# A change to a kernel

A Trainium2 kernel in raw Bass. Each change is traced through the code before it is run; then its result is given, and at the end why.

## The inputs

From the reference program:

~~~python
D_MODEL = 1024
BATCH = 1
SEQ = 1024
DEPTH = 1
DEC_BATCH = 8
DEC_SEQ = 8
PAST_LEN = 2048
PAGE_SIZE = 128
HEAD_DIM = 64
MIX_WIDTH = D_MODEL
RET_HEADS = MIX_WIDTH // 2 // HEAD_DIM
SWA_HEADS = MIX_WIDTH // 2 // HEAD_DIM
SWA_KV_HEADS = 2
SWA_GROUP = SWA_HEADS // SWA_KV_HEADS
WINDOW = 128
SWA_BLOCK = WINDOW
RET_CHUNK = 128
D_FF = ((8 * D_MODEL // 3 + 127) // 128) * 128
RET_W = RET_HEADS * HEAD_DIM
SWA_W = SWA_HEADS * HEAD_DIM
KV_W = SWA_KV_HEADS * HEAD_DIM
IN_COLS = 4 * RET_W + SWA_W + 2 * KV_W
LN_EPS = 1e-5
GN_EPS = 1e-5
DN_ALPHA = (2.0 * DEPTH) ** 0.25
DN_BETA = (8.0 * DEPTH) ** -0.25
kernel_name = "hymba_retention_swa_sink_macaron_deepnorm_step"
_drawn_inputs = setup_inputs
def setup_inputs(seed: int = 0) -> dict:
    key = jax.random.key(seed)
    ks = jax.random.split(key, 18)
    n = lambda i, shape: jax.random.normal(ks[i], shape, jnp.float32)
    return {
        "x_prompt": n(0, (BATCH, SEQ, D_MODEL)),
        "x_sample": n(1, (DEC_BATCH, DEC_SEQ, D_MODEL)),
        "state_ret": 0.5 * n(2, (DEPTH, DEC_BATCH, RET_HEADS, HEAD_DIM, HEAD_DIM)),
        "cache_swa_k": n(3, (DEPTH, DEC_BATCH, WINDOW, SWA_KV_HEADS, HEAD_DIM)),
        "cache_swa_v": n(4, (DEPTH, DEC_BATCH, WINDOW, SWA_KV_HEADS, HEAD_DIM)),
        "ln_gain": 1.0 + 0.02 * n(5, (DEPTH, 3, D_MODEL)),
        "ln_bias": 0.02 * n(6, (DEPTH, 3, D_MODEL)),
        "w_in": n(7, (DEPTH, D_MODEL, IN_COLS)) * D_MODEL ** -0.5,
        "ret_gn_w": 1.0 + 0.02 * n(8, (DEPTH, RET_W)),
        "swa_sinks": 0.5 * n(9, (DEPTH, SWA_HEADS)),
        "w_out": n(10, (DEPTH, MIX_WIDTH, D_MODEL)) * (MIX_WIDTH ** -0.5 * DN_BETA),
        "ffn1_gate": n(11, (DEPTH, D_MODEL, D_FF)) * D_MODEL ** -0.5,
        "ffn1_up": n(12, (DEPTH, D_MODEL, D_FF)) * D_MODEL ** -0.5,
        "ffn1_down": n(13, (DEPTH, D_FF, D_MODEL)) * (D_FF ** -0.5 * DN_BETA),
        "ffn2_gate": n(14, (DEPTH, D_MODEL, D_FF)) * D_MODEL ** -0.5,
        "ffn2_up": n(15, (DEPTH, D_MODEL, D_FF)) * D_MODEL ** -0.5,
        "ffn2_down": n(16, (DEPTH, D_FF, D_MODEL)) * (D_FF ** -0.5 * DN_BETA),
    }
def setup_inputs(seed=0):
    import zlib
    import numpy as np
    out = dict(_drawn_inputs(seed))
    spreads = {}
    factors = {'ret_gn_w': 8.0, 'swa_sinks': 7.676}
    for name, (base, spread) in spreads.items():
        noise = np.random.default_rng([zlib.crc32(name.encode()), seed]).standard_normal(out[name].shape)
        drawn = base * np.exp(spread * noise) if base else spread * noise
        out[name] = __import__('jax').numpy.asarray(drawn.astype(out[name].dtype))
    for name, factor in factors.items():
        out[name] = (out[name] * factor).astype(out[name].dtype)
    return out
~~~

## The kernel

This version passes the check below. Parts that the changes do not touch are left out, as marked.

~~~python
from contextlib import ExitStack
import numpy as np
import concourse.bass as bass
from concourse import mybir
F32 = mybir.dt.float32
F32R = mybir.dt.float32r
ACT = mybir.ActivationFunctionType
ALU = mybir.AluOpType
AX = mybir.AxisListType
P = 128
D_MODEL = 1024
D_FF = 2816
KT = D_MODEL // P
FT = D_FF // P
SEQ = 1024
DEC_BATCH, DEC_SEQ = 8, 8
DEC = DEC_BATCH * DEC_SEQ
TOK = SEQ + DEC
HEADS, HD = 8, 64
PAIRS = HEADS // 2
KVH = 2
GROUP = HEADS // KVH
WINDOW = 128
BLOCKS = SEQ // P
EPS = 1e-5
ALPHA = 2.0 ** 0.25
QSCALE = HD ** -0.5
MASKED = -1e30
CHUNKS = [(0, 362), (362, 726), (726, TOK)]
CW = max(b - a for a, b in CHUNKS)
RET, SWA = 0, 1
class Core:
    def __init__(self, nc, semaphore, psum):
        self.nc, self.semaphore, self.psum = nc, semaphore, psum
        self.banks = [psum[:, 512 * n:512 * n + 512] for n in range(8)]
class Stage:
    def __init__(self, sync=None, scalar=None, gpsimd=None, tensor=None, vector=None, sync_early=None,
                 sync_x=None, sync_small=None, gpsimd_second=None,
                 second_ready=None, outputs_stored=None, weights_split=None,
                 ready=None,
                 scalar_early=None, gpsimd_early=None, x_ready=None, acc_ready=None,
                 products_done=None, end=None, sync_rows=None, scale=None, wait_x=None, parts=0,
                 added=None, sync_second=None):
        self.sync, self.scalar, self.gpsimd, self.tensor, self.vector = sync, scalar, gpsimd, tensor, vector
        self.sync_x, self.sync_small = sync_x, sync_small
        self.gpsimd_second = gpsimd_second
        self.second_ready, self.outputs_stored = second_ready, outputs_stored
        self.weights_split, self.ready = weights_split, ready
        self.sync_early, self.scalar_early, self.gpsimd_early = sync_early, scalar_early, gpsimd_early
        self.x_ready, self.acc_ready, self.products_done, self.end = x_ready, acc_ready, products_done, end
        self.sync_rows, self.scale, self.wait_x, self.parts = sync_rows, scale, wait_x, parts
        self.added, self.sync_second = added, sync_second
class Layout:
    def __init__(self, nc, at):
        self.nc, self.at = nc, at
    def put(self, name, shape, dtype=F32):
        t = self.nc.alloc_sbuf_tensor_at(name, shape, dtype, offset=self.at)
        self.at += -(-int(np.prod(shape[1:])) * 4 // 32) * 32
        return t
    def put_raw_and_low(self, name, shape):
        at = self.at
        raw = self.put(name + "_raw", shape)
        self.at = at
        return raw, self.put(name + "_low", shape, F32R)
def three_passes(pe, out, weights, moving, first, last):
    (wh, wl), (xh, xl) = weights, moving
    pe.matmul(out, wh, xh, start=first, stop=False)
    pe.matmul(out, wh, xl, start=False, stop=False)
    return pe.matmul(out, wl, xh, start=False, stop=last)
def load_stage(core, x_in, x_tok_in, small_in, small, ones_head, eps, eps_twice, acc, xh, x_raw, xl):
    sem = lambda n: core.semaphore("load_" + n)
    parts = [(c, k0, k1) for c, cuts in ((0, (0, 2, 4, 6, 8)), (1, (0, 8)), (2, (0, 8))) for k0, k1 in zip(cuts, cuts[1:])]
    x_loaded = [sem(f"x_loaded{n}") for n in range(len(parts))]
    small_loaded, hi_done, lo_done, scaled, filled, rows_loaded = map(
        sem, ("small_loaded", "hi_done", "lo_done", "scaled", "filled", "rows_loaded"))
# ... lines 76 to 82 left out
    def sync_rows(sp):
        sp.dma_start(acc[:, 0:BLOCKS, :], x_tok_in[0:SEQ, :].rearrange("(t p) d -> p t d", p=P)).then_inc(rows_loaded, 16)
        sp.dma_start(acc[DEC:P, BLOCKS, :], x_tok_in[SEQ:TOK, :]).then_inc(rows_loaded, 16)
    def gpsimd(pool):
        pool.memset(ones_head[:, :], 0.0).then_inc(filled, 1)
        pool.memset(eps[:, :], EPS).then_inc(filled, 1)
        pool.memset(eps_twice[:, :], 4 * EPS).then_inc(filled, 1)
# ... lines 90 to 94 left out
    def scalar(act, n):
# ... lines 96 to 98 left out
        act.activation(xh[:, k0:k1, a:b], x_raw[:, k0:k1, a:b], ACT.Copy).then_inc(hi_done, 1)
    def vector(dve):
        for n, (c, k0, k1) in enumerate(parts):
            a, b = CHUNKS[c]
            dve.wait_ge(hi_done, n + 1)
            dve.tensor_tensor(xl[:, k0:k1, a:b], x_raw[:, k0:k1, a:b], xh[:, k0:k1, a:b].bitcast(F32),
                              ALU.subtract).then_inc(lo_done, 1)
    def scale(dve):
        dve.wait_ge(rows_loaded, 32)
        dve.tensor_scalar(acc[:, 0:BLOCKS, :], acc[:, 0:BLOCKS, :], 2 * ALPHA, None, ALU.mult).then_inc(scaled, 1)
        dve.tensor_scalar(acc[DEC:P, BLOCKS, :], acc[DEC:P, BLOCKS, :], 2 * ALPHA, None, ALU.mult).then_inc(scaled, 1)
# ... lines 110 to 113 left out
    return Stage(sync_x=sync_x, sync_small=sync_small, sync_rows=sync_rows, gpsimd=gpsimd, scalar=scalar,
                 vector=vector, scale=scale, wait_x=wait_x, parts=len(parts), acc_ready=(scaled, 2))
class FfnBuffers:
    def __init__(self, tag, even, odd, work):
        self.hi, self.raw, self.low = [], [], []
        for s, place in enumerate((even, odd)):
            self.hi.append([place.put(f"{tag}w_hi{s}{j}", [P, KT, P], F32R) for j in range(3)])
            pairs = [place.put_raw_and_low(f"{tag}w{s}{j}", [P, KT, P]) for j in range(3)]
            self.raw.append([raw for raw, _ in pairs])
            self.low.append([low for _, low in pairs])
        self.h_hi = [work.put(f"{tag}h_hi{s}", [P, TOK], F32R) for s in range(2)]
        self.h_lo = [work.put(f"{tag}h_lo{s}", [P, TOK], F32R) for s in range(2)]
        self.silu = work.put(tag + "silu", [P, 3, CW])
        self.h_full = work.put(tag + "h_full", [P, 3, CW])
def ffn_stage(core, tag, buffers, w_in, acc, xh, xl, wait_x, acc_ready, norm, room=None, banks_free=None,
              first_norm=None):
    w_hi, w_raw, w_lo = buffers.hi, buffers.raw, buffers.low
    h_hi, h_lo, silu, h_full = buffers.h_hi, buffers.h_lo, buffers.silu, buffers.h_full
    GATE, UP, DOWN = range(3)
    NC_ = len(CHUNKS)
    DOWNS = 2 * TOKEN_TILES
    sem = lambda n: core.semaphore(tag + n)
    gate_ps, up_ps, down_ps = core.banks[0:4:2], core.banks[1:4:2], core.banks[4:8]
    staged = [sem(f"staged{j}") for j in range(3)]
# ... lines 138 to 143 left out
    down_done, down_free = sem("down_done"), sem("down_free")
    A, B = FT - 2, FT - 1
# ... lines 146 to 163 left out
    def load(sp, f, s, j):
        src = w_in[f, :, j, :] if isinstance(f, int) else w_in[bass.ds(f, 1), :, j, :].rearrange("a p n -> (a p) n")
        sp.dma_start(flat(w_raw[s][j]), src).then_inc(staged[j], 16)
# ... lines 167 to 169 left out
    def sync(sp):
# ... lines 171 to 177 left out
        def next_weights(f, s):
            sp.wait_ge(down_done, DOWNS * (f - 1))
# ... lines 180 to 190 left out
        sp.wait_ge(down_done, DOWNS * (B - 1))
        load(sp, B, 1, DOWN)
    def round_part(act, f, s, j):
        act.wait_ge(staged[j], 16 * f + 16)
        act.activation(flat(w_hi[s][j]), flat(w_raw[s][j]), ACT.Copy).then_inc(down_hi if j == DOWN else gu_hi, 1)
# ... lines 196 to 256 left out
    def split(pool, f, s, j):
        done, rounded, n = (down_split, down_hi, f + 1) if j == DOWN else (gu_split, gu_hi, 2 * f + j + 1)
        pool.wait_ge(rounded, n)
        pool.tensor_tensor(flat(w_lo[s][j]), flat(w_raw[s][j]), flat(w_hi[s][j]).bitcast(F32),
                           ALU.subtract).then_inc(done, 1)
# ... lines 262 to 277 left out
    def tensor(pe):
# ... lines 279 to 296 left out
        def down(f, s):
            pe.wait_ge(down_split, f + 1)
            for t in range(TOKEN_TILES):
# ... lines 300 to 306 left out
                for half in range(2):
                    n, d = 2 * t + half, slice(512 * half, 512 * half + 512)
                    pe.wait_ge(down_free, DOWNS * f + n + 1 + DOWNS - 4)
# ... lines 310 to 313 left out
                    pe.matmul(out, h_hi[s][:, u], lo, start=False, stop=True).then_inc(down_done, 1)
        def last_down(t):
            if t in (0, 2, 5):
                c = chunk_of_tile(t)
                pe.wait_ge(h_lo_done, max(number(A, c), number(B, c)) + 1)
# ... lines 319 to 321 left out
            for half in range(2):
                n, d = 2 * t + half, slice(512 * half, 512 * half + 512)
                pe.wait_ge(down_free, DOWNS * (A + 1) + n + 1 - 4)
# ... lines 325 to 330 left out
                mm.then_inc(down_done, 1)
# ... lines 332 to 345 left out
        gate_up(A, 0, 0)
        down(A - 1, 1)
        gate_up(A, 0, 1)
# ... lines 349 to 352 left out
        gate_up(A, 0, 2)
# ... lines 354 to 367 left out
    def vector(dve):
        def h_chunk(f, s, c):
# ... lines 370 to 375 left out
            dve.tensor_tensor(h_full[:, at, 0:b - a], up_ps[pair_of(f, s, c)][:, 0:b - a],
                              silu[:, at, 0:b - a], ALU.mult).then_inc(pair_free, 1)
        def split_h(f, s, c):
            a, b = CHUNKS[c]
            dve.wait_ge(h_hi_done, number(f, c) + 1)
            dve.tensor_tensor(h_lo[s][:, a:b], h_full[:, buffer_of(f, s, c), 0:b - a],
                              h_hi[s][:, a:b].bitcast(F32), ALU.subtract).then_inc(h_lo_done, 1)
        def h_and_split(f, s, c):
            h_chunk(f, s, c)
            split_h(f, s, c)
        def rows_of(t):
            return slice(DEC, P) if t == BLOCKS else slice(0, P)
        def add_part(f, s, n):
            t, d, r = n // 2, slice(512 * (n % 2), 512 * (n % 2) + 512), rows_of(n // 2)
            dve.wait_ge(down_free, DOWNS * f + n + 1)
            dve.wait_ge(down_done, DOWNS * f + n + 1)
            dve.tensor_tensor(acc[r, t, d], down_ps[(n + 2 * s) % 4][r, :], acc[r, t, d], ALU.add).then_inc(down_free, 1)
        def add_down(f, s, ns=range(DOWNS)):
# ... lines 394 to 401 stand in the diff
            h_and_split(f, s, 0)
            h_and_split(f, s, 1)
            h_chunk(f, s, 2)
            add_down(f - 1, 1 - s, range(3))
            split_h(f, s, 2)
# ... lines 407 to 417 stand in the diff
            first_norm.low(dve, TOKEN_TILES - 1)
        h_and_split(0, 0, 1)
        h_and_split(0, 0, 2)
        dve.wait_ge(*acc_ready)
        dve.sem_inc(down_free, DOWNS)
        tiles(dve, step)
        h_and_split(A, 0, 0)
        add_down(A - 1, 1)
        h_and_split(A, 0, 1)
        h_and_split(B, 1, 0)
        h_and_split(B, 1, 1)
        norm_tile(0)
# ... lines 430 to 449 stand in the diff
                 sync=sync, scalar=scalar, gpsimd=gpsimd, tensor=tensor, vector=vector,
# ... lines 451 to 464 stand in the diff
            self.x_ready = self.lo_done
        if rescale is not None:
            self.rescaled = sem("rescaled")
            self.acc_ready = (self.rescaled, TOKEN_TILES)
        if keep is not None or y_out is not None:
            self.stored = sem("stored")
    def tile(self, t):
        return self.acc[self.part(t), t, :]
    def part(self, t):
        return slice(DEC, P) if t == BLOCKS else slice(0, P)
# ... lines 475 to 508 stand in the diff
        r = self.part(t)
        pe.wait_ge(self.affine, t + 1)
        if t:
            pe.wait_ge(self.lo_done, t)
        w = DEC if t == BLOCKS else P
        for k in range(KT):
            mm = pe.transpose(self.turn_ps[:, P * k:P * k + w], self.acc[r, t, P * k:P * k + P], self.ident[r, r])
        mm.then_inc(self.turned, 1)
    def turned_tile(self, t):
        return self.turn_ps[:, :].rearrange("p (k n) -> p k n", k=KT)[:, :, 0:DEC if t == BLOCKS else P]
    def high(self, act, t):
        if self.xh is None:
            return
        a, b = tile_tokens(t)
        act.wait_ge(self.turned, t + 1)
        act.activation(self.xh[:, :, a:b], self.turned_tile(t), ACT.Copy).then_inc(self.hi_done, 1)
    def low(self, dve, t):
        if self.xh is None:
            return
        a, b = tile_tokens(t)
        dve.wait_ge(self.hi_done, t + 1)
        dve.tensor_tensor(self.xl[:, :, a:b], self.turned_tile(t), self.xh[:, :, a:b].bitcast(F32),
                          ALU.subtract).then_inc(self.lo_done, 1)
        if self.scale is not None:
            dve.wait_ge(self.turned, t + 1)
            dve.tensor_scalar(self.tile(t), self.tile(t), self.scale, None, ALU.mult).then_inc(self.rescaled, 1)
    def keep(self, sp, t):
        sp.wait_ge(self.affine, t + 1)
        sp.dma_start(self.kept_at[t, self.part(t), :], self.tile(t)).then_inc(self.stored, 16)
    def store(self, sp):
        for t in range(TOKEN_TILES):
            a, b = tile_tokens(t)
            sp.wait_ge(self.affine, t + 1)
            sp.dma_start(self.y_out[a:b, :], self.tile(t)).then_inc(self.stored, 16)
        sp.wait_ge(self.stored, 16 * TOKEN_TILES)
TOKEN_TILES = BLOCKS + 1
TILES_OF_CHUNK = (3, 6, TOKEN_TILES)
def project_tile(pe, out, w_hi, w_lo, xh, xl, a, b):
    for k in range(KT):
        d = slice(P * k, P * k + P)
        mm = three_passes(pe, out[:, 0:b - a], (w_hi[:, d], w_lo[:, d]), (xh[:, k, a:b], xl[:, k, a:b]),
# ... lines 550 to 554 left out
def retention_projection_stage(core, at, first_at, w_in, w_small, xh, xl, ident, q_t, k_t, gate_t, k_tok, v_tok,
# ... lines 556 to 558 left out
    m = Layout(core.nc, at)
    k_turn = m.put(tag + "k_turn", [P, TOK])
    v_turn = m.put(tag + "v_turn", [P, TOK])
    first = Layout(core.nc, first_at)
    w_hi, w_raw, w_lo = [], [], []
    for j, place in enumerate((first, first, m, m)):
        w_hi.append(place.put(f"{tag}w_hi{j}", [P, D_MODEL], F32R))
        raw, low = place.put_raw_and_low(f"{tag}w{j}", [P, D_MODEL])
        w_raw.append(raw)
        w_lo.append(low)
        if j == 0:
            tables_at = first.at
    Q, K, V, GATE = range(4)
    TILES = 4 * PAIRS
    FIRST = [(c, j) for c in range(len(CHUNKS)) for j in range(4)]
    sem = lambda n: core.semaphore(tag + n)
    proj_ps, turn_ps = core.banks[4:8], core.banks[0:3]
    staged = [sem(f"staged{j}") for j in range(4)]
    hi_done, lo_done = sem("hi_done"), sem("lo_done")
    proj_done = sem("proj_done")
    proj_free = sem("proj_free")
    turned = sem("turned")
    turn_free = sem("turn_free")
    k_copied = sem("k_copied")
    zeroed = sem("zeroed")
    def sync_early(sp):
        for j in (Q, K):
# ... lines 586 to 593 stand in the diff
            sp.dma_start(w_raw[j][:, :], w_in[bass.ds(4 * t + j, 1), :, :].rearrange("a p n -> (a p) n")).then_inc(staged[j], 16)
        for j in range(4):
            reload(1, j, 3 + len(FIRST) - 4 + j + 1)
        with sp.Fori(2, PAIRS) as t:
            for j in range(4):
                reload(t, j, 3 + 12 * (t - 1) + 3 * j + 3)
    def round_tile(act, t, j):
        act.wait_ge(staged[j], 16 * t + 16)
        act.activation(w_hi[j][:, :], w_raw[j][:, :], ACT.Copy).then_inc(hi_done, 1)
    def scalar_early(act):
        act.sem_inc(proj_free, 4)
        round_tile(act, 0, Q)
        round_tile(act, 0, K)
    def scalar(act):
        def evacuate_chunk(t, j, c, n):
# ... lines 609 to 615 left out
            elif j == V:
# ... lines 617 to 619 left out
            act.activation(out, ps, func).then_inc(proj_free, 1)
        def evacuate(t, j):
# ... lines 622 to 624 left out
            if j == V:
# ... lines 626 to 630 left out
        def step(t, last):
            for j in range(4):
                if not (last and j == GATE):
                    next_tile(t, j)
                evacuate(t, j)
        round_tile(act, 0, V)
        round_tile(act, 0, GATE)
# ... lines 638 to 647 left out
    def split(pool, t, j):
        pool.wait_ge(hi_done, 4 * t + j + 1)
        pool.tensor_tensor(w_lo[j][:, :], w_raw[j][:, :], w_hi[j][:, :].bitcast(F32),
                           ALU.subtract).then_inc(lo_done, 1)
# ... lines 652 to 659 left out
    def gpsimd(pool):
        def copy_k(t, c, filled):
            a, b = CHUNKS[c]
            pool.wait_ge(proj_free, filled)
# ... lines 664 to 680 left out
    def tensor(pe):
        pe.sem_inc(turned, 6)
        pe.sem_inc(proj_done, 3)
        def project_chunk(t, j, c, n):
            a, b = CHUNKS[c]
            pe.wait_ge(proj_free, 12 * t + n + 1)
            project_tile(pe, proj_ps[(n + 2) % 4], w_hi[j], w_lo[j], xh, xl, a, b).then_inc(proj_done, 1)
# ... lines 688 to 691 left out
        def turn(t, src, j):
            pe.wait_ge(proj_free, 4 + (len(FIRST) if isinstance(t, int) else 12 * t + 3 * j + 3))
# ... lines 694 to 718 left out
    def vector(dve):
        dve.sem_inc(turn_free, 3)
        dve.wait_ge(zeroed, 2)
        def step(t):
            for j in (K, V):
                for n, (u0, u1) in enumerate(TURN_BATCHES):
                    dve.wait_ge(turned, 6 + 6 * t + 3 * (j - K) + n + 1)
                    heads = bass.ds(t * P, P)
                    for u in range(u0, u1):
                        rows = P if u < BLOCKS else DEC
# ... lines 729 to 740 left out
    return Stage(sync_early=sync_early, scalar_early=scalar_early, gpsimd_early=gpsimd_early,
                 gpsimd_second=gpsimd_second, weights_split=(proj_done, 3 + 12 * (PAIRS - 1) + 6), end=tables_at,
                 sync_second=sync_second,
                 ready=[(proj_free, 4 + 3 * TILES), (k_copied, 3 + 3 * PAIRS), (turn_free, 3 + 6 * PAIRS)],
                 sync=sync, scalar=scalar, gpsimd=gpsimd, tensor=tensor, vector=vector)
def retention_stage(core, at, tables_at, tables_room, ready, tables, g_chunk, g_dec, state_in, q_t, k_t, k_tok, v_tok, state_out,
# ... lines 747 to 761 left out
    sem = lambda n: core.semaphore(tag + n)
    score_ps, out_ps, kv_ps = [core.banks[4:6], core.banks[6:8]], core.banks[0:2], core.banks[2:4]
    mask_in, decay_in, tables_in, dec_in = map(sem, ("mask_in", "decay_in", "tables_in", "dec_in"))
    scored, masked, q_ready, kv_done, state_done, out_done, out_read, owned, stored, dec_state_done, \
        zeroed = map(sem, ("scored", "masked", "q_ready", "kv_done", "state_done", "out_done",
# ... lines 767 to 772 left out
    def wait_ready(eng):
        for semaphore, value in ready:
            eng.wait_ge(semaphore, value)
# ... lines 776 to 788 left out
    def gpsimd(pool):
        wait_ready(pool)
        pool.wait_ge(decay_in, 16)
        for n in range(LAST + 1):
# ... lines 793 to 798 left out
            pool.tensor_tensor(q_dec[n % 2][:, :, 0:w], q_t[:, :, a:b], decay[:, :, :],
                               ALU.mult).then_inc(q_ready, 1)
            if n >= 1:
                hd = n - 1
                pool.tensor_tensor(
# ... lines 804 to 806 left out
                    ALU.mult).then_inc(owned, 1)
    def tensor(pe):
# ... lines 809 to 853 left out
        for semaphore, value in ready[:2]:
# ... lines 855 to 873 left out
    def vector(dve):
        wait_ready(dve)
        dve.wait_ge(mask_in, 16)
        for n in range(LAST + 1):
# ... lines 878 to 882 left out
            for h in range(2):
# ... lines 884 to 887 left out
                dve.tensor_tensor(probs[n % 2][0:w, h, 0:w * PAIRS], score_ps[n % 2][h][0:w, 0:w * PAIRS],
                                  table, ALU.mult).then_inc(masked, 1)
# ... lines 890 to 894 left out
            for t in range(PAIRS):
# ... lines 896 to 898 left out
                else:
                    dve.wait_ge(state_done, PAIRS * (n - 1) + t + 1)
                    dve.scalar_tensor_tensor(state[n % 2][:, t, :], state[(n - 1) % 2][:, t, :],
                                             g_chunk[:, t:t + 1], kv, ALU.mult, ALU.add).then_inc(state_done, 1)
# ... lines 903 to 918 left out
def group_norm_and_projection_stage(core, at, at_small, at_rstd, gn_sum, gn_spread, ones_head, eps, gn_w, o_t, gate_t,
                                    mix_hi, mix_lo, w_in, xh, xl, ident, q_t, k_t, v_tok, room):
    tag = "gp_"
    K, V = PAIRS, PAIRS + 1
    TILES = PAIRS + 2
# ... lines 924 to 933 left out
    squares = [m.put(f"{tag}squares{i}", [P, PAIRS, CW]) for i in range(2)]
    rstd = Layout(core.nc, at_rstd).put(tag + "rstd", [HEADS, CW])
    sem = lambda n: core.semaphore(tag + n)
    mean_ps, var_ps, spread_ps, ps = core.banks[0:2], core.banks[2], core.banks[3:5], core.banks[5:8]
    turn_ps = core.banks[0:2]
    tables_in, mean_done, centred, squared, var_done, std_done, rstd_done, spread_done, scaled, \
        gated, mix_hi_done = map(sem, (
            "tables_in", "mean_done", "centred", "squared", "var_done", "std_done", "rstd_done",
            "spread_done", "scaled", "gated", "mix_hi_done"))
    staged = [sem(f"staged{s}") for s in range(2)]
    hi_done, lo_done = sem("hi_done"), sem("lo_done")
    proj_done, proj_free = sem("proj_done"), sem("proj_free")
    turned, turn_free, zeroed = sem("turned"), sem("turn_free"), sem("zeroed")
    def sync(sp):
        sp.wait_ge(*room)
        sp.dma_start(stage[:, 0, :], w_in[0]).then_inc(staged[0], 16)
        sp.dma_start(sum_w[:, :, :], gn_sum).then_inc(tables_in, 16)
        sp.dma_start(spread_w[:, :, :], gn_spread).then_inc(tables_in, 16)
        for n in range(1, TILES):
            if n >= 2:
                sp.wait_ge(lo_done, n - 1)
            sp.dma_start(stage[:, n % 2, :], w_in[n]).then_inc(staged[n % 2], 16)
    def tensor(pe):
        def means(c):
            a, b = CHUNKS[c]
            for t in range(PAIRS):
                u = PAIRS * c + t
                if u >= 2:
                    pe.wait_ge(centred, u - 1)
                pe.matmul(mean_ps[u % 2][:, 0:b - a], ones_head[:, :], o_t[:, t, a:b],
                          start=True, stop=True).then_inc(mean_done, 1)
        def variance(c):
            a, b = CHUNKS[c]
            pe.wait_ge(squared, c + 1)
# ... lines 968 to 982 left out
        def project(n):
            pe.wait_ge(lo_done, n + 1)
            for c, (a, b) in enumerate(CHUNKS):
                if n:
                    pe.wait_ge(proj_free, N * (n - 1) + c + 1)
                project_tile(pe, ps[c], w_hi[n % 2], w_lo[n % 2], xh, xl, a, b).then_inc(proj_done, 1)
# ... lines 989 to 1004 left out
        pe.wait_ge(centred, PAIRS * N)
        pe.wait_ge(proj_free, N * TILES)
# ... lines 1007 to 1014 left out
    def vector(dve):
        def centre(c):
            a, b = CHUNKS[c]
            for t in range(PAIRS):
                dve.wait_ge(mean_done, PAIRS * c + t + 1)
                dve.tensor_tensor(o_t[:, t, a:b], o_t[:, t, a:b], mean_ps[(PAIRS * c + t) % 2][:, 0:b - a],
                                  ALU.subtract).then_inc(centred, 1)
        def invert(c):
            a, b = CHUNKS[c]
            dve.wait_ge(std_done, c + 1)
            dve.reciprocal(rstd[:, 0:b - a], rstd[:, 0:b - a]).then_inc(rstd_done, 1)
        def gate(c):
            a, b = CHUNKS[c]
            for t in range(PAIRS):
# ... lines 1029 to 1031 left out
                dve.wait_ge(squared, c + 1)
                dve.scalar_tensor_tensor(o_t[:, t, a:b], o_t[:, t, a:b], gn_w[:, t:t + 1],
                                         spread_ps[u % 2][:, 0:b - a], ALU.mult, ALU.mult).then_inc(scaled, 1)
            for t in range(PAIRS):
                dve.wait_ge(scaled, PAIRS * c + t + 1)
                dve.tensor_tensor(o_t[:, t, a:b], o_t[:, t, a:b], gate_t[:, t, a:b],
                                  ALU.mult).then_inc(gated, 1)
# ... lines 1039 to 1048 left out
        for n, (u0, u1) in enumerate(TURN_BATCHES):
            dve.wait_ge(turned, n + 1)
            for u in range(u0, u1):
                rows = P if u < BLOCKS else DEC
                i = dve.tensor_copy(v_tok[0:rows, u, :], turn_ps[n % 2][0:rows, P * (u - u0):P * (u - u0) + P])
            i.then_inc(turn_free, 1)
    def scalar(act):
        def square(c):
            a, b = CHUNKS[c]
            act.wait_ge(centred, PAIRS * c + PAIRS)
            if c >= 2:
                act.wait_ge(var_done, c - 1)
            act.activation(squares[c % 2][:, :, 0:b - a], o_t[:, :, a:b], ACT.Square).then_inc(squared, 1)
        def deviation(c):
# ... lines 1063 to 1066 left out
            act.activation(rstd[:, 0:b - a], var_ps[0:HEADS, 0:b - a], ACT.Sqrt,
                           bias=eps[0:HEADS, 0:1]).then_inc(std_done, 1)
# ... lines 1069 to 1072 left out
        def round_tile(n):
            act.wait_ge(staged[n % 2], 16 * (n // 2) + 16)
# ... lines 1075 to 1077 left out
        def evacuate(n):
            for c, (a, b) in enumerate(CHUNKS):
                act.wait_ge(proj_done, N * n + c + 1)
                out = q_t[:, n, a:b] if n < PAIRS else k_t[:, a:b] if n == K else v_turn[:, a:b]
                act.activation(out, ps[c][:, 0:b - a], ACT.Copy).then_inc(proj_free, 1)
# ... lines 1083 to 1103 left out
    def gpsimd(pool):
        def split_tile(n):
            pool.wait_ge(hi_done, n + 1)
            pool.tensor_tensor(w_lo[n % 2][:, :], stage[:, n % 2, :], w_hi[n % 2][:, :].bitcast(F32),
                               ALU.subtract).then_inc(lo_done, 1)
# ... lines 1109 to 1124 left out
class OutWeights:
    def __init__(self, core, at, w_out):
        m = Layout(core.nc, at)
        self.hi = [m.put(f"ow_hi{k}", [P, D_MODEL], F32R) for k in range(KT)]
        pairs = [m.put_raw_and_low(f"ow{k}", [P, D_MODEL]) for k in range(KT)]
        self.raw, self.low = [raw for raw, _ in pairs], [low for _, low in pairs]
        self.w_out, self.end = w_out, m.at
        self.staged = [core.semaphore(f"ow_staged{k}") for k in range(KT // 2)]
        self.hi_done, self.lo_done = core.semaphore("ow_hi_done"), core.semaphore("ow_lo_done")
    def load(self, sp, k):
        sp.dma_start(self.raw[k][:, :], self.w_out[P * k:P * k + P, :]).then_inc(self.staged[k // 2], 16)
    def round(self, act, k):
        act.wait_ge(self.staged[k // 2], 32)
        act.activation(self.hi[k][:, :], self.raw[k][:, :], ACT.Copy).then_inc(self.hi_done, 1)
    def split(self, pool, k):
        pool.wait_ge(self.hi_done, k + 1)
        pool.tensor_tensor(self.low[k][:, :], self.raw[k][:, :], self.hi[k][:, :].bitcast(F32),
                           ALU.subtract).then_inc(self.lo_done, 1)
def attention_stage(core, at, at_caches, tables, sinks, sinks_dec, caches, q_t, k_t, v_tok, ident,
# ... lines 1144 to 1146 left out
    SLOTS = 4
    scores = [m.put(f"{tag}scores{i}", [P, GROUP * 2 * P]) for i in range(SLOTS)]
    turned = [[m.put(f"{tag}turned{i}{kb}", [P, GROUP * P]) for kb in range(2)] for i in range(2)]
    stats = [m.put(f"{tag}stats{i}", [P, 6, GROUP]) for i in range(SLOTS)]
    TOP, NEG, SUM, SINK, DEN, INV = range(6)
    mc = Layout(core.nc, at_caches)
    bias = mc.put(tag + "bias", [P, KVH, GROUP, 2 * P])
# ... lines 1154 to 1160 left out
    KEYS = P + DEC
    sem = lambda n: core.semaphore(tag + n)
    score_ps, turn_ps, out_ps = [core.banks[0:2], core.banks[2:4]], core.banks[4:6], core.banks[6:8]
    bias_in = [sem(f"bias_in{h}") for h in range(KVH)]
    tables_in, dec_in, scored, biased, maxed, topped, negated, sink_exped, summed, inverted, \
        normed, turn_done, turn_read, out_done, hi_done, lo_done, stored, q_ordered = map(sem, (
# ... lines 1167 to 1186 left out
    def sync(sp):
        for h in range(KVH):
            sp.dma_start(bias[:, h, :, :], tables["bias"][:, h, :, :]).then_inc(bias_in[h], 16)
# ... lines 1190 to 1206 left out
    def tensor(pe):
        def score(i):
# ... lines 1209 to 1212 left out
            if n == BLOCKS:
                pe.wait_ge(dec_in, 32)
                pe.wait_ge(q_ordered, GROUP)
                for s in range(DEC_BATCH):
                    rows = slice(32 * (s % 4), 32 * (s % 4) + 32)
                    half = KEYS * (s // 4)
# ... lines 1219 to 1277 left out
    def vector(dve):
# ... lines 1279 to 1296 left out
        def top(i):
# ... lines 1298 to 1305 left out
            dve.tensor_scalar(per_group(i, NEG), per_group(i, TOP), -1.0, None, ALU.mult).then_inc(negated, 1)
        def denominator(i):
            dve.wait_ge(sink_exped, i + 1)
            dve.tensor_tensor(per_group(i, DEN), per_group(i, SUM), per_group(i, SINK), ALU.add).then_inc(summed, 1)
            dve.wait_ge(summed, i + 1)
            dve.reciprocal(per_group(i, INV), per_group(i, DEN)).then_inc(inverted, 1)
        def low_part(i):
# ... lines 1313 to 1323 left out
            else:
                dve.tensor_tensor(mix_lo[d, PAIRS:2 * PAIRS, P * n:P * n + P],
                                  out_ps[h][d, :].rearrange("p (t q) -> p t q", t=GROUP),
                                  mix_hi[d, PAIRS:2 * PAIRS, P * n:P * n + P].bitcast(F32),
                                  ALU.subtract).then_inc(lo_done, 1)
# ... lines 1329 to 1336 left out
    def scalar(act):
        def exponentials(i):
# ... lines 1339 to 1341 left out
            for g in range(shape(i)[0]):
                act.activation(s[:, g, :], s[:, g, :], ACT.Exp, bias=stats[i % SLOTS][:, NEG, g:g + 1],
                               accum_out=stats[i % SLOTS][:, SUM, g:g + 1])
            act.activation(per_group(i, SINK), per_group(i, SINK), ACT.Exp).then_inc(sink_exped, 1)
        def read_turned(i):
# ... lines 1347 to 1350 left out
            for kb in range(2):
# ... lines 1352 to 1354 left out
                rows = DEC if n == BLOCKS and kb == 1 else P
# ... lines 1356 to 1389 left out
    def gpsimd(pool):
# ... lines 1391 to 1394 left out
        for i in range(LAST):
            n, h = ITEMS[i]
            groups, k0, k1 = shape(i)
            pool.wait_ge(inverted, i + 1)
            s = scores_of(i)
            pool.tensor_tensor(s, s, per_group(i, INV).unsqueeze(2).to_broadcast([P, groups, k1 - k0]),
                               ALU.mult).then_inc(normed, 1)
            if 1 <= i <= KT:
                out_weights.split(pool, i - 1)
    return Stage(sync=sync, tensor=tensor, vector=vector, scalar=scalar, gpsimd=gpsimd)
def output_projection_stage(core, weights, mix_hi, mix_lo, acc, kept, kept_done, norm):
    tag = "op_"
    sem = lambda n: core.semaphore(tag + n)
    BANKS = 4
# ... lines 1409 to 1411 left out
    proj_done, proj_free = sem("proj_done"), sem("proj_free")
    def sync(sp, n):
        sp.wait_ge(*kept_done)
        if n == len(THIRDS):
            sp.dma_start(acc[DEC:P, BLOCKS, :], kept[BLOCKS, DEC:P, :]).then_inc(x_loaded[n], 16)
        else:
            t0, t1 = THIRDS[n]
            sp.dma_start(acc[:, t0:t1, :], kept[t0:t1, :, :].rearrange("t p d -> p t d")).then_inc(x_loaded[n], 16)
    def scalar(act):
        for t in range(TOKEN_TILES):
# ... lines 1422 to 1424 left out
    def gpsimd(pool):
        for t in range(BLOCKS):
            norm.gain(pool, t)
    def tensor(pe):
        pe.wait_ge(weights.lo_done, KT)
        for t in range(TOKEN_TILES):
            u = slice(TOK - P, TOK) if t == BLOCKS else slice(P * t, P * t + P)
            for half in range(2):
                n, d = 2 * t + half, slice(512 * half, 512 * half + 512)
                pe.wait_ge(proj_free, n + 1)
                out = ps[n % BANKS]
                for k in range(KT):
                    pe.matmul(out, mix_hi[:, k, u], weights.hi[k][:, d], start=k == 0, stop=False)
                    pe.matmul(out, mix_lo[:, k, u], weights.hi[k][:, d], start=False, stop=False)
                    mm = pe.matmul(out, mix_hi[:, k, u], weights.low[k][:, d], start=False, stop=k == KT - 1)
                mm.then_inc(proj_done, 1)
            if t >= 2:
                norm.turn(pe, t - 2)
    def vector(dve):
        dve.sem_inc(proj_free, BANKS)
        for t in range(TOKEN_TILES):
            r = norm.part(t)
            if t in (0, 3, 6, BLOCKS):
                dve.wait_ge(x_loaded[(t + 1) // 3], 16)
            for half in range(2):
# ... lines 1450 to 1464 stand in the diff
SMALL = {}
for _name, _width in (("gn_w", PAIRS), ("g_chunk", PAIRS),
                      ("g_dec", PAIRS), ("sinks", HEADS), ("sinks_dec", KVH), ("k_decay", HEADS),
                      ("k_decay_dec", HEADS), ("ident", P)):
    _at = sum(s.stop - s.start for s in SMALL.values())
    SMALL[_name] = slice(_at, _at + _width)
SMALL_W = SMALL["ident"].stop
def decoder_layer_kernel(nc, i, o):
    with ExitStack() as ctx:
        core = Core(
            nc=nc, semaphore=lambda name: ctx.enter_context(nc.semaphore(name)),
            psum=ctx.enter_context(nc.psum_tensor("bank", [P, 8 * 512], F32)))
        decoder_layer(core, i, o)
def one_stage_block(nc, stage):
# ... lines 1479 to 1484 left out
def decoder_layer(core, i, o):
    nc = core.nc
    base = Layout(nc, -(-nc.sbuf_base // 32) * 32)
    x_at = base.at
    xh = base.put("x_hi", [P, KT, TOK], F32R)
    x_raw, xl = base.put_raw_and_low("x", [P, KT, TOK])
    small = base.put("small", [P, SMALL_W + 2])
    ones_head = base.put("ones_head", [P, P])
    eps, eps_twice = small[:, SMALL_W:SMALL_W + 1], small[:, SMALL_W + 1:SMALL_W + 2]
    part = lambda name: small[:, SMALL[name]]
    ident = part("ident")
    mixer_at = base.at
    acc = base.put("acc", [P, TOKEN_TILES, D_MODEL])
    free = base.at
    kept = nc.dram_tensor("kept_rows", (TOKEN_TILES, P, D_MODEL), F32, kind="Internal").ap()
    m = Layout(nc, mixer_at)
# ... lines 1501 to 1503 left out
    m = Layout(nc, free)
    ret_k = m.put("ret_k", [P, PAIRS, TOK])
    ret_k_tok = m.put("ret_k_tok", [P, TOKEN_TILES, HEADS * HD])
    ret_v_tok = m.put("ret_v_tok", [P, TOKEN_TILES, HEADS * HD])
    ret_at = m.at
    m = Layout(nc, free)
    mix_hi = m.put("mix_hi", [P, KT, TOK], F32R)
    mix_lo = m.put("mix_lo", [P, KT, TOK], F32R)
    mix_end = m.at
    att_q = Layout(nc, free + 4 * PAIRS * TOK).put("att_q", [P, PAIRS, TOK])
    mix_lo_att_at = free + 3 * 4 * PAIRS * TOK
    m = Layout(nc, mix_end)
    att_k = m.put("att_k", [P, TOK])
    att_v_tok = m.put("att_v_tok", [P, TOKEN_TILES, P])
    att_end = m.at
    padded = lambda n: -(-4 * n // 32) * 32
    slots_at = ret_at + 2 * padded(TOK) + 4 * padded(D_MODEL)
    weights = Layout(nc, free)
# ... lines 1522 to 1541 stand in the diff
                                          ret_gate, ret_k_tok, ret_v_tok, norm1, ffn1.products_done, ffn1.added)
    retention = retention_stage(core, ret_at, ret_proj.end, ret_proj.weights_split, ret_proj.ready, i, part("g_chunk"),
                                part("g_dec"), i["state"], ret_q, ret_k, ret_k_tok, ret_v_tok,
                                o["state_prompt"], o["state_dec"])
    with nc.Block() as block:
        @block.sync
        def _(sp):
            load.sync_x(sp, 0)
            ffn1.sync_early(sp)
            for n in range(1, load.parts):
                load.sync_x(sp, n)
            load.sync_small(sp)
            load.sync_rows(sp)
            norm1.load_rows(sp, i["ln_rows"][0])
            ret_proj.sync_early(sp)
            ffn1.sync(sp)
            for t in range(5):
                norm1.keep(sp, t)
            ret_proj.sync_second(sp)
            for t in range(5, TOKEN_TILES):
                norm1.keep(sp, t)
# ... lines 1563 to 1584 left out
        def _(dve):
            load.vector(dve)
            load.scale(dve)
            ffn1.vector(dve)
            ret_proj.vector(dve)
            retention.vector(dve)
        @block.tensor
        def _(pe):
            ffn1.tensor(pe)
            ret_proj.tensor(pe)
            retention.tensor(pe)
    one_stage_block(nc, group_norm_and_projection_stage(
        core, att_end, mix_lo_att_at, gates_end, i["gn_sum"], i["gn_spread"], ones_head, eps, part("gn_w"), ret_q, ret_gate,
        mix_hi, mix_lo, i["w_att"], xh, xl, ident, att_q, att_k, att_v_tok, retention.outputs_stored))
# ... lines 1599 to 1608 stand in the diff
    ffn2 = ffn_stage(core, "f2_", ffn2_buffers, i["ffn2"], acc, xh2, xl2, wait_x2, norm2.acc_ready, norm3,
                     room=out_proj.products_done, banks_free=out_proj.added, first_norm=norm2)
    with nc.Block() as block:
        @block.sync
        def _(sp):
            out_proj.sync(sp, 0)
            norm2.load_rows(sp, i["ln_rows"][1])
            out_proj.sync(sp, 1)
            out_proj.sync(sp, 2)
            out_proj.sync(sp, 3)
            ffn2.sync_early(sp)
            ffn2.sync(sp)
            norm3.load_rows(sp, i["ln_rows"][2])
            norm3.store(sp)
        @block.gpsimd
        def _(pool):
# ... lines 1625 to 1627 left out
            norm3.gain(pool, 7)
# ... lines 1629 to 1641 left out
def shape_constants():
# ... lines 1643 to 1651 left out
    def rows(a):
# ... lines 1653 to 1660 left out
    bias = np.where((back >= 0) & (back <= WINDOW), -slopes.reshape(KVH, GROUP, 1, 1) * back, MASKED)
# ... lines 1662 to 1665 left out
        for half in range(2):
# ... lines 1667 to 1770 left out
~~~

## The check

Each version is built for the chip and then run in the instruction-level simulator with its race detector on. The run must end, and the outputs must be finite and agree with the reference within bounds. A version can fail by a data race, a semaphore race, a deadlock, NaN or inf, wrong values, a read of memory that it has not written, or a refusal by the build. The simulator fills memory that was never written with NaN and refuses most reads of bytes that still belong to an earlier tile. The race detector takes semaphore waits and drains, with what follows from them, as order. Queue order serves between TensorE's matmuls and transposes, except in the row-tile case below; on another engine it does not order a compute instruction's write after an earlier compute instruction's read, whatever the distance. It also counts as data races, when nothing orders them, two engines on one PSUM bank and 32-partition quadrant, reads included; two matmuls from different row tiles of one tiling mode into one bank and quadrant; and two Pool instructions in which different Q7 cores both read or both write the same 16 partitions, the cores being counted from each operand's start partition. A wait on an engine's compute instruction covers its earlier compute instructions. Most reads of SBUF or PSUM bytes last written under another tensor's name are refused, padding included.

## Change 1, to the kernel above

~~~diff
--- before.py
+++ after.py
@@ -394,8 +394,13 @@
             for n in ns:
                 add_part(f, s, n)
         def add_last(t):
-            for n in (2 * t, 2 * t + 1):
-                add_part(A, 0, n)
+            r = rows_of(t)
+            for half in range(2):
+                n, d = 2 * t + half, slice(512 * half, 512 * half + 512)
+                dve.wait_ge(down_done, DOWNS * A + n + 1)
+                dve.wait_ge(down_free, DOWNS * A + n + 1)
+                dve.scalar_tensor_tensor(acc[r, t, d], down_ps[n % 4][r, :], 1.0, acc[r, t, d], ALU.mult, ALU.add,
+                                         accum_out=norm.row_sum(t, half)).then_inc(down_free, 1)
         def added(t):
             return down_free, DOWNS * (A + 1) + 2 * t + 2
         def step(f, s):
@@ -407,11 +412,12 @@
             add_down(f - 1, 1 - s, range(3, DOWNS))
         def norm_tile(t):
             add_last(t)
-            norm.statistics(dve, t, added(t))
+            norm.mean(dve, t, added(t))
+            if 3 <= t < TOKEN_TILES - 1:
+                norm.low(dve, t - 3)
             if t:
+                norm.invert(dve, t - 1)
                 norm.shift(dve, t - 1)
-            norm.invert(dve, t)
-            norm.centre(dve, t)
         h_and_split(0, 0, 0)
         if first_norm:
             first_norm.low(dve, TOKEN_TILES - 2)
@@ -430,20 +436,14 @@
         norm_tile(1)
         h_and_split(A, 0, 2)
         norm_tile(2)
-        norm.low(dve, 0)
         norm_tile(3)
-        norm.low(dve, 1)
         norm_tile(4)
         h_and_split(B, 1, 2)
-        norm.low(dve, 2)
-        norm_tile(5)
-        norm.low(dve, 3)
-        norm_tile(6)
-        norm.low(dve, 4)
-        norm_tile(7)
-        norm_tile(8)
-        norm.gain(dve, 8)
-        norm.shift(dve, 8)
+        for t in range(5, TOKEN_TILES):
+            norm_tile(t)
+        norm.invert(dve, TOKEN_TILES - 1)
+        norm.centre_and_gain(dve, TOKEN_TILES - 1)
+        norm.shift(dve, TOKEN_TILES - 1)
         for t in range(5, TOKEN_TILES):
             norm.low(dve, t)
     return Stage(sync_early=sync_early, scalar_early=scalar_early, gpsimd_early=gpsimd_early,
@@ -451,14 +451,15 @@
                  products_done=(down_done, DOWNS * (A + 1)),
                  added=lambda n: (down_free, DOWNS * (A + 1) + n))
 class Norm:
-    def __init__(self, core, tag, eps, acc, rows, stats, ident, turn_ps, xh=None, xl=None, keep=None,
+    def __init__(self, core, tag, eps, acc, rows, stats, squares, ident, turn_ps, xh=None, xl=None, keep=None,
                  rescale=None, y_out=None):
         self.eps, self.acc, self.rows, self.stats, self.ident = eps, acc, rows, stats, ident
+        self.squares = squares
         self.turn_ps, self.xh, self.xl = turn_ps, xh, xl
         self.kept_at, self.scale, self.y_out = keep, rescale, y_out
         sem = lambda n: core.semaphore(tag + n)
-        self.rows_loaded, self.counted, self.aggregated, self.deviated, self.inverted = map(
-            sem, ("rows_loaded", "counted", "aggregated", "deviated", "inverted"))
+        self.rows_loaded, self.averaged, self.squared, self.deviated, self.inverted = map(
+            sem, ("rows_loaded", "averaged", "squared", "deviated", "inverted"))
         self.centred, self.gained, self.affine = map(sem, ("centred", "gained", "affine"))
         if xh is not None:
             self.turned, self.hi_done, self.lo_done = map(sem, ("turned", "hi_done", "lo_done"))
@@ -475,34 +476,43 @@
     def load_rows(self, sp, src):
         sp.dma_start(self.rows[:, 0, :], src[0]).then_inc(self.rows_loaded, 16)
         sp.dma_start(self.rows[:, 1, :], src[1]).then_inc(self.rows_loaded, 16)
-    def statistics(self, dve, t, ready):
+    def row_sum(self, t, half):
+        return self.stats[self.part(t), t, half:half + 1]
+    def mean(self, dve, t, summed):
         r = self.part(t)
-        dve.wait_ge(*ready)
-        for h in range(2):
-            dve.bn_stats(self.stats[r, t, 6 * h:6 * h + 6], self.acc[r, t, 512 * h:512 * h + 512]).then_inc(self.counted, 1)
-        dve.wait_ge(self.counted, 2 * t + 2)
-        dve.bn_aggr(self.stats[r, t, 12:14], self.stats[r, t, 0:12]).then_inc(self.aggregated, 1)
+        dve.wait_ge(*summed)
+        dve.tensor_scalar(self.stats[r, t, 2:3], self.row_sum(t, 0), self.row_sum(t, 1), -1.0 / D_MODEL,
+                          ALU.add, ALU.mult).then_inc(self.averaged, 1)
     def deviation(self, act, t):
         r = self.part(t)
-        act.wait_ge(self.aggregated, t + 1)
-        act.activation(self.stats[r, t, 14:15], self.stats[r, t, 13:14], ACT.Sqrt,
-                       bias=self.eps[r, 0:1]).then_inc(self.deviated, 1)
+        act.wait_ge(self.averaged, t + 1)
+        act.activation(self.squares[r, :], self.tile(t), ACT.Square, bias=self.stats[r, t, 2:3],
+                       accum_out=self.stats[r, t, 3:4]).then_inc(self.squared, 1)
+        act.wait_ge(self.squared, t + 1)
+        if t < BLOCKS:
+            act.activation(self.tile(t), self.tile(t), ACT.Identity, bias=self.stats[r, t, 2:3]).then_inc(self.centred, 1)
+        act.activation(self.stats[r, t, 4:5], self.stats[r, t, 3:4], ACT.Sqrt, bias=self.eps[r, 0:1],
+                       scale=1.0 / D_MODEL).then_inc(self.deviated, 1)
+    def gain(self, pool, t):
+        pool.wait_ge(self.rows_loaded, 32)
+        pool.wait_ge(self.centred, t + 1)
+        pool.tensor_tensor(self.tile(t), self.tile(t), self.rows[:, 0, :], ALU.mult).then_inc(self.gained, 1)
+    def centre_and_gain(self, dve, t):
+        r = self.part(t)
+        dve.wait_ge(self.rows_loaded, 32)
+        dve.wait_ge(self.squared, t + 1)
+        dve.scalar_tensor_tensor(self.tile(t), self.tile(t), self.stats[r, t, 2:3], self.rows[r, 0, :],
+                                 ALU.add, ALU.mult).then_inc(self.gained, 1)
     def invert(self, dve, t):
         r = self.part(t)
         dve.wait_ge(self.deviated, t + 1)
-        dve.reciprocal(self.stats[r, t, 15:16], self.stats[r, t, 14:15]).then_inc(self.inverted, 1)
-    def centre(self, dve, t):
+        dve.reciprocal(self.stats[r, t, 5:6], self.stats[r, t, 4:5]).then_inc(self.inverted, 1)
+    def shift(self, dve, t):
         r = self.part(t)
         dve.wait_ge(self.inverted, t + 1)
-        dve.tensor_scalar(self.tile(t), self.tile(t), self.stats[r, t, 12:13], self.stats[r, t, 15:16],
-                          ALU.subtract, ALU.mult).then_inc(self.centred, 1)
-    def gain(self, eng, t):
-        eng.wait_ge(self.rows_loaded, 32)
-        eng.wait_ge(self.centred, t + 1)
-        eng.tensor_tensor(self.tile(t), self.tile(t), self.rows[self.part(t), 0, :], ALU.mult).then_inc(self.gained, 1)
-    def shift(self, dve, t):
         dve.wait_ge(self.gained, t + 1)
-        dve.tensor_tensor(self.tile(t), self.tile(t), self.rows[self.part(t), 1, :], ALU.add).then_inc(self.affine, 1)
+        dve.scalar_tensor_tensor(self.tile(t), self.tile(t), self.stats[r, t, 5:6], self.rows[r, 1, :],
+                                 ALU.mult, ALU.add).then_inc(self.affine, 1)
     def turn(self, pe, t):
         if self.xh is None:
             return
@@ -586,8 +596,9 @@
             sp.dma_start(w_raw[j][:, :], w_in[j]).then_inc(staged[j], 16)
     def sync_second(sp):
         sp.wait_ge(*room)
-        for j in (V, GATE):
-            sp.dma_start(w_raw[j][:, :], w_in[j]).then_inc(staged[j], 16)
+        sp.dma_start(w_raw[V][:, :], w_in[V]).then_inc(staged[V], 16)
+        sp.wait_ge(norm.squared, TOKEN_TILES)
+        sp.dma_start(w_raw[GATE][:, :], w_in[GATE]).then_inc(staged[GATE], 16)
     def sync(sp):
         def reload(t, j, used):
             sp.wait_ge(proj_done, used)
@@ -1450,15 +1461,16 @@
                 n, d = 2 * t + half, slice(512 * half, 512 * half + 512)
                 dve.wait_ge(proj_done, n + 1)
                 dve.scalar_tensor_tensor(acc[r, t, d], acc[r, t, d], ALPHA, ps[n % BANKS][r, :],
-                                         ALU.mult, ALU.add).then_inc(proj_free, 1)
-            norm.statistics(dve, t, (proj_free, BANKS + 2 * t + 2))
+                                         ALU.mult, ALU.add, accum_out=norm.row_sum(t, half)).then_inc(proj_free, 1)
+            norm.mean(dve, t, (proj_free, BANKS + 2 * t + 2))
+            if t >= 3:
+                norm.low(dve, t - 3)
             if t:
+                norm.invert(dve, t - 1)
                 norm.shift(dve, t - 1)
-            norm.invert(dve, t)
-            norm.centre(dve, t)
-            if t >= 2:
-                norm.low(dve, t - 2)
-        norm.gain(dve, TOKEN_TILES - 1)
+        norm.low(dve, TOKEN_TILES - 3)
+        norm.invert(dve, TOKEN_TILES - 1)
+        norm.centre_and_gain(dve, TOKEN_TILES - 1)
         norm.shift(dve, TOKEN_TILES - 1)
     return Stage(sync=sync, scalar=scalar, gpsimd=gpsimd, tensor=tensor, vector=vector,
                  products_done=(proj_done, 2 * TOKEN_TILES), added=(proj_free, BANKS + 2 * TOKEN_TILES))
@@ -1522,20 +1534,22 @@
     ffn1_buffers = FfnBuffers("f1_", weights, weights, weights)
     m = Layout(nc, max(slots_at, weights.at))
     rows1 = m.put("n1_rows", [P, 2, D_MODEL])
-    stats1 = m.put("n1_stats", [P, TOKEN_TILES, 16])
+    stats1 = m.put("n1_stats", [P, TOKEN_TILES, 6])
+    squares1 = weights.put("n1_squares", [P, D_MODEL])
     first_at = m.at
     out_weights = OutWeights(core, x_at, i["w_out"])
     even = Layout(nc, mix_end)
     rows2 = even.put("n2_rows", [P, 2, D_MODEL])
-    stats2 = even.put("n2_stats", [P, TOKEN_TILES, 16])
-    stats3 = even.put("n3_stats", [P, TOKEN_TILES, 16])
+    stats2 = even.put("n2_stats", [P, TOKEN_TILES, 6])
+    stats3 = even.put("n3_stats", [P, TOKEN_TILES, 6])
+    squares2 = Layout(nc, out_weights.end).put("n2_squares", [P, D_MODEL])
     odd = Layout(nc, x_at)
     ffn2_buffers = FfnBuffers("f2_", even, odd, odd)
     m = Layout(nc, free)
     xh2 = m.put("x2_hi", [P, KT, TOK], F32R)
     xl2 = m.put("x2_lo", [P, KT, TOK], F32R)
     load = load_stage(core, i["x"], i["x_rows"], i["small"], small, ones_head, eps, eps_twice, acc, xh, x_raw, xl)
-    norm1 = Norm(core, "n1_", eps_twice, acc, rows1, stats1, ident, core.psum[:, 1024:2048], xh, xl, keep=kept)
+    norm1 = Norm(core, "n1_", eps_twice, acc, rows1, stats1, squares1, ident, core.psum[:, 1024:2048], xh, xl, keep=kept)
     ffn1 = ffn_stage(core, "f1_", ffn1_buffers, i["ffn1"], acc, xh, xl, load.wait_x, load.acc_ready, norm1)
     ret_proj = retention_projection_stage(core, ret_at, first_at, i["w_ret"],
                                           (part("k_decay"), part("k_decay_dec")), xh, xl, ident, ret_q, ret_k,
@@ -1599,10 +1613,10 @@
     one_stage_block(nc, attention_stage(core, att_end, mixer_at, i, part("sinks"), part("sinks_dec"),
                                         {"k": i["k_cache"], "v": i["v_cache"]}, att_q, att_k, att_v_tok, ident,
                                         mix_hi, mix_lo, o, out_weights))
-    norm2 = Norm(core, "n2_", eps, acc, rows2, stats2, ident, core.psum[:, 3072:4096], xh2, xl2, rescale=2 * ALPHA)
+    norm2 = Norm(core, "n2_", eps, acc, rows2, stats2, squares2, ident, core.psum[:, 3072:4096], xh2, xl2, rescale=2 * ALPHA)
     out_proj = output_projection_stage(core, out_weights, mix_hi, mix_lo, acc, kept,
                                        (norm1.stored, 16 * TOKEN_TILES), norm2)
-    norm3 = Norm(core, "n3_", eps_twice, acc, rows2, stats3, ident, None, y_out=o["y"])
+    norm3 = Norm(core, "n3_", eps_twice, acc, rows2, stats3, squares2, ident, None, y_out=o["y"])
     def wait_x2(pe, c, k):
         if k == 0:
             pe.wait_ge(norm2.x_ready, TILES_OF_CHUNK[c])
~~~

### Trace

Step 1. The hunks in order.
- `add_last`: two `scalar_tensor_tensor` per tile with `accum_out=norm.row_sum(t, half)`; `down_free` +1 each, banks 4 to 7.
- `norm_tile`: `mean`, `low(t-3)` for t = 3..7, then `invert(t-1)` and `shift(t-1)`.
- `ffn_stage` tail: loop 5..8, then invert, `centre_and_gain` and shift of tile 8, then `low` 5..8.
- `Norm.__init__`: takes `squares`; semaphores `averaged` and `squared` replace `counted` and `aggregated`.
- `Norm` methods: stats columns 0..5; ACT squares and centres; Pool multiplies by the gain; DVE shifts with 1/std.
- `sync_second`: the GATE load waits for `norm.squared` >= 9.
- Output projection: `accum_out` and the new order.
- Layout: stats go from 16 to 6 wide; `n1_squares` sits at `weights.at`, `n2_squares` at `out_weights.end`.
- Constructors of norm1, norm2 and norm3 pass the squares buffers.

Step 2. `add_last`. Tile 0 has n = 0, 1; tile 4 has n = 8, 9; tile 8 has n = 16, 17. The waits are `down_done` and `down_free` >= 18A+n+1, as in the removed `add_part(A, 0, n)`, with s = 0 giving bank n % 4. The instruction has one PSUM tensor input and one SBUF tensor input, the immediate 1.0 and an SBUF accumulator, so at most one tensor input comes from PSUM. The previous write of acc is behind the `down_free` wait. The accumulator is covered by the same instruction's increment, and `mean` waits for `added(t)` = 18(A+1)+2t+2, which is both halves. Closed.

Step 3. Statistics by value. Column 2 = (s0+s1)·(-1/1024) = -mean. Square with bias -mean accumulates the squared deviations; Sqrt with scale 1/1024 and bias eps gives std; the reciprocal gives 1/std. `gain` multiplies (x-mean) by the gain, and `shift` computes that times 1/std plus bias. The arithmetic agrees with the removed form. `mean` uses two [P,1] fp32 operands, one as tensor and one as pointer scalar, starting on the same partition; that raises no quadrant mismatch.

Step 4. ACT ordering in `deviation`. Square reads acc tile t; `act.wait_ge(self.squared, t + 1)` precedes the in-place Identity, and the same wait precedes the read of column 3. The next tile's Square overwrites squares after that wait too. Tile 8 skips Identity, and DVE centres it after `squared` >= 9. Sqrt of tile 8 touches only columns 3 and 4. Closed.

Step 5. `gained` has two incrementers. Pool makes 1..8 and DVE the ninth. Before `centre_and_gain(8)`, DVE has run `shift(7)`, which waited for `gained` >= 8, so the ninth increment is ordered. `shift(0)` runs in `norm_tile(1)`, `shift(4)` in `norm_tile(5)`, and `shift(8)` waits for 9. Each `shift` also waits for its own `inverted` count. Closed.

Step 6. Low parts. In `norm_tile` t = 3..7 gives low 0..4, and the final loop gives 5..8: nine in order. The turn of tile t waits for `lo_done` >= t. In the output projection, low 0..5 come from t = 3..8, then low(6), and ffn2's vector prints `first_norm.low(dve, TOKEN_TILES - 2)` and later the last. All nine occur. The ACT order of deviation and high is left out, so a cycle there cannot be formed from printed lines.

Step 7. Layout of norm1, in bytes from `free`. Does `n1_squares` clear its neighbours? `FfnBuffers` with all three places equal to `weights`:
- 6 hi of 8·128·4 = 4096: 24576.
- 6 raw/low pairs of 4096, each pair sharing bytes: 24576, sum 49152.
- 4 of h_hi/h_lo, 1088·4 = 4352: 17408, sum 66560.
- silu and h_full: CW = 364, 3·364·4 = 4368, padded to 4384, twice: 8768, sum 75328.

So `weights.at` = 75328. Next `ret_at`: 4·1088·4 = 17408, plus twice 9·512·4 = 18432, gives 54272. `slots_at` = 54272 + 2·4352 + 4·4096 = 79360. `m = Layout(nc, max(slots_at, weights.at))` starts at 79360, so `n1_rows` is [79360, 87552).

`squares1 = weights.put("n1_squares", [P, D_MODEL])` takes [75328, 79424). The gap is only 79360 - 75328 = 4032 bytes, and the buffer needs 4096. The last 64 bytes of squares, columns 1008..1023, are the first 64 bytes of `n1_rows`, that is `rows[:, 0, 0:16]`, the first 16 gains.

Step 8. The GATE slot, as a cross-check. From `ret_at`, two turns reach 62976; V hi and raw reach 71168; GATE hi reaches 75264; GATE raw is [75264, 79360). It overlaps squares, and `sp.wait_ge(norm.squared, TOKEN_TILES)` orders that reload after the last Square. That side is closed. No wait was added for the `n1_rows` side.

Step 9. Who orders the 64 bytes? `load_rows` issues a DMA on SP into `rows[:, 0, :]`, incrementing `rows_loaded`. The printed waits on `rows_loaded` are in `gain` (Pool) and `centre_and_gain` (DVE, tile 8). ACT's first `act.activation(self.squares[r, :], ...)` waits only for `averaged` >= 1, produced by DVE's mean after the down products. Could later weight loads on SP imply the order? The Trainium skill's DMA: Bandwidth & Descriptors page says completion is not FIFO per issuing engine and that only the full count shows that all data landed. So no printed wait on `rows_loaded` leads from the row load's completion to ACT's write: likely two unordered writes of the same bytes.

Step 10. The following tiles add another pair. Pool's `gain(0)` waits for `centred` >= 1 and reads `rows[:, 0, :]`. ACT's Square of tile 1 waits for `averaged` >= 2, and `mean(1)` precedes `shift(0)`, the DVE wait on `gained`. Nothing holds Square(1) behind `gain(0)`: a read against an unordered write. `gain(0)` also reads 16 columns last written as `n1_squares`, which would be refused as another tensor's data, and the gains would be squares in value.

Step 11. Norm2. `out_weights.end` = x_at + 8·(4096+4096) = x_at + 65536, and squares2 ends at x_at + 69632, exactly where xh and x_raw end. ffn2's odd buffers take 24576+17408+8768 = 50752, below 65536. `rows2` is elsewhere. Norm2 and norm3 share squares on ACT alone, behind `squared` waits. No overlap there.

Step 12. Ranking. The 64-byte overlap is fixed by the layout on every schedule. If step 9 holds, the first event on it is ACT's Square of tile 0 against the unordered row load; the foreign-name read in `gain(0)` comes after, and wrong gains after that. The forecast is a data race, with the refused read as the close alternative.

Verdict before the run: it fails with a data race (chance of passing: 4 in 100).

### Result

The version read memory that it had not written, or went out of bounds.

~~~text
RuntimeError: Attempt to read data for sbuf tensor n1_rows_89 (id: 46) accessed memory that's potentially conflicting with
  - n1_squares_91 (line 57, 
~~~

## Trying a fix

Steps 7 and 10 found it: `n1_squares` [75328, 79424) covers the first 64 bytes of `n1_rows`, which starts at 79360. The message, cut after its line number, names those two tensors. The repair must reserve all 4096 bytes before `max(slots_at, weights.at)` places `n1_rows`.

~~~diff
--- before.py
+++ after.py
@@ -1533,8 +1533,8 @@
     weights = Layout(nc, free)
     ffn1_buffers = FfnBuffers("f1_", weights, weights, weights)
+    squares1 = weights.put("n1_squares", [P, D_MODEL])
     m = Layout(nc, max(slots_at, weights.at))
     rows1 = m.put("n1_rows", [P, 2, D_MODEL])
     stats1 = m.put("n1_stats", [P, TOKEN_TILES, 6])
-    squares1 = weights.put("n1_squares", [P, D_MODEL])
     first_at = m.at
     out_weights = OutWeights(core, x_at, i["w_out"])
~~~

With `weights.at` at 79424, rows follow squares directly, which removes the overlap. Rows move up 64 bytes while the stats shrink from 576 to 224, so `first_at` ends 288 bytes below its original place and space suffices. The GATE reload still waits for `squared`, and `n2_squares` ends at the end of `xl`. The remaining risks are a left-out buffer that relied on the old `first_at`, and a later fault the early stop hid. Chance of passing: 86 in 100.

The patched version passed the check.

The pass confirms that disjoint ranges remove the refused read. It does not show what a chip does, since the patched version was not run on one. The patch cures the fault for 64 bytes, adds no wait and keeps the whole change.

## Why change 1 failed

The deciding rule comes from the stated check: most reads of bytes last written under another tensor's name are refused. The message does not name the instructions. Pool's `gain` for tile 0 is the likely reader, since it waits for `centred`, which follows Square of tile 0.

Before the change there was no squares buffer, so nothing was appended to `weights` after `m` was placed.

A chip would be harmed too, though not run. If the row load lands before Square, the first gains become squared deviations. If it lands later, nothing printed keeps the next Square from overwriting them.

The trace in hindsight. Steps 7 and 10 reached the cause. Step 12 went wrong: it ranked "ACT's Square of tile 0 against the unordered row load" first because that write comes earlier. It took the pair as unordered, although ACT waits in `round_part` for the full counts of later 128-partition weight loads on SP, and by the page each SDMA engine's increment lands only after every earlier write from that engine.

The printed lines made the refusal all but certain. ACT issues the Identity that `gain` waits for only after `act.wait_ge(self.squared, t + 1)`, so Square has by then written its last columns. Unless the row load lands after it, the read meets foreign bytes. That load is issued far earlier, before `ffn1.sync(sp)`, so the late landing that would avoid this is remote.

The race of step 10 follows from the printed waits, but ACT's and Pool's own code in `ffn_stage`, where a further wait could stand, is left out, and the run reported no race. The patched version lacks it, because its buffers are disjoint. The overlap of step 8 with GATE raw stays there, where `sp.wait_ge(norm.squared, TOKEN_TILES)` orders it.

To carry over. When a buffer is appended to one layout cursor after a second cursor was derived from it, add up both ranges in bytes. If they overlap, check whether an ordinary read of one buffer follows a write of the other: this checker refused that read before it reported any race.
